# A change to a kernel

A Trainium2 kernel in raw Bass. Each change is traced through the code before it is run; then its result is given, and at the end why.

## The inputs

From the reference program:

~~~python
D_MODEL = 1024
BATCH = 1
SEQ = 256
DEPTH = 1
HEAD_DIM = 64
FOX_HEADS = 8
NSA_HEADS = 8
NSA_KV_HEADS = 2
CMP_BLOCK = 32
CMP_STRIDE = 16
CMP_HIDDEN = 256
SLC_BLOCK = 64
SLC_TOPK = 16
WINDOW = 512
Q_BLOCK = 128
N_GROUPS = 4
EXPERTS_PER_GROUP = 4
N_EXPERTS = N_GROUPS * EXPERTS_PER_GROUP
TOP_K_IN_GROUP = 2
D_EXPERT = 512
RMS_EPS = 1e-6
NEG_INF = -1e30
FORCE_SCORE = 1e4
FOX_W = FOX_HEADS * HEAD_DIM
NSA_W = NSA_HEADS * HEAD_DIM
NSA_KV_W = NSA_KV_HEADS * HEAD_DIM
IN_COLS = (FOX_W, FOX_W, FOX_W, FOX_HEADS,
           NSA_W, NSA_KV_W, NSA_KV_W, NSA_KV_W, NSA_KV_W, NSA_KV_W, NSA_KV_W, 3 * NSA_HEADS,
           D_MODEL, D_MODEL)
D_IN = sum(IN_COLS)
DEPTH_2 = 2
EXPAND = 2
MIX_WIDTH = EXPAND * D_MODEL
HG_WIDTH = MIX_WIDTH // 2
HG_HEAD_DIM = 128
HG_HEADS = HG_WIDTH // HG_HEAD_DIM
HG_CHUNK = 64
ATT_WIDTH = MIX_WIDTH - HG_WIDTH
ATT_HEAD_DIM = 64
ATT_HEADS = ATT_WIDTH // ATT_HEAD_DIM
ATT_KV_HEADS = max(1, ATT_HEADS // 8)
WINDOW_2 = 128
def setup_inputs(seed=0):
    out = dict(first_inputs(seed))
    for name, value in second_inputs(seed + 1).items():
        if name != "x":
            out[name + "_2"] = value
    return out
def setup_inputs(seed=0):
    import zlib
    import numpy as np
    out = dict(_drawn_inputs(seed))
    spreads = {}
    factors = {'norm_mix_g': 3.344,
     'fox_q_g': 8.0,
     'fox_k_g': 8.0,
     'nsa_q_g': 8.0,
     'nsa_k_g': 8.0,
     'cmp_k_pos': 3.819,
     'b_group': 22.898,
     'b_router': 30.946,
     'lb_param_2': 50.584,
     'sinks_2': 21.055,
     'cmp_v_pos': 5.132,
     'norm_ffn_g': 3.996,
     'g_pre_2': 4.814,
     'g_post_2': 7.105,
     'g_head_2': 7.11}
    for name, (base, spread) in spreads.items():
        noise = np.random.default_rng([zlib.crc32(name.encode()), seed]).standard_normal(out[name].shape)
        drawn = base * np.exp(spread * noise) if base else spread * noise
        out[name] = jnp.asarray(drawn.astype(out[name].dtype))
    for name, factor in factors.items():
        out[name] = (out[name] * factor).astype(out[name].dtype)
    return out
~~~

## The kernel

This version passes the check below. Parts that the changes do not touch are left out, as marked.

~~~python
from contextlib import ExitStack
import numpy as np
import concourse.bass as bass
from concourse import mybir
from concourse.alu_op_type import AluOpType as ALU
ACT = mybir.ActivationFunctionType
F32 = mybir.dt.float32
F32R = mybir.dt.float32r
U32 = mybir.dt.uint32
I32 = mybir.dt.int32
AX = mybir.AxisListType.X
P = 128
# ... lines 13 to 29 left out
PANEL = 4096
HALF = PANEL // 2
RING = 4
# ... lines 33 to 39 left out
N_PANELS = PN_L2 + LAYERS * L2_PANELS
Z5 = 288
PRM = {}
# ... lines 43 to 98 left out
class Piece:
    def __init__(self, number, load, part, cols, hi, lo, hi_count, lo_count, buf, free):
        self.number, self.load, self.part, self.cols = number, load, part, cols
        self.hi, self.lo, self.hi_count, self.lo_count = hi, lo, hi_count, lo_count
        self.buf, self.free = buf, free
def weight_pieces(halves):
    pieces, hi_n, lo_n = [], {"act": 0, "dve": 0}, {"dve": 0, "pool": 0}
    apart = {2 * (T_L2 + L2_TAKES * (l + 1)) - APART + i: PIECES + i for l in range(LAYERS) for i in range(APART)}
    used_by, turn = {}, 0
    for load, (_, cols, engines) in enumerate(halves):
        for part, (hi, lo) in enumerate(engines or ()):
            hi_n[hi] += 1
            lo_n[lo] += 1
            n = len(pieces)
            buf = apart.get(n, turn % PIECES)
            turn += n not in apart
            pieces.append(Piece(n, load, part, cols, hi, lo, hi_n[hi], lo_n[lo], buf, used_by.get(buf, -2) // 2 + 1))
            used_by[buf] = n
    assert len(pieces) == 2 * N_TAKES
    return pieces
def at_takes(table, jobs):
# ... lines 120 to 126 left out
    for take in table:
        def place(x):
            return order.index("turn_late" if x[0] == "turn" and x[1] in behind_weigh else x[0])
        mine = sorted((x for x in table[take] if x[0] in order), key=place)
        table[take] = [x for x in table[take] if x[0] not in order] + mine
def beside_block1():
# ... lines 133 to 142 left out
    table[30].insert(table[30].index(("compress", 2)), ("weigh_now", 7))
# ... lines 144 to 167 left out
    def wait_ge(self, sem, n):
        if n > self.seen.get(sem.name, 0):
            self.engine.wait_ge(sem, n)
            self.seen[sem.name] = n
# ... lines 172 to 183 left out
def build(nc, panels, x_in, prm_in, lay_in, pre_in, post_in, head_in, c1_in, c2_in, out):
    ctx = ExitStack()
    with ctx:
        V, A, T, G = nc.vector, nc.scalar, nc.tensor, nc.gpsimd
        pe, dve, act, pool, sp = Queue(T), Queue(V), Queue(A), Queue(G), Queue(nc.sync)
# ... lines 189 to 198 left out
        ring = sb("ring", RING * HALF)
# ... lines 200 to 242 left out
        def prmc(name, a=0, b=None):
            lo, hi = PRM[name]
            return prm[:, lo + a:(hi if b is None else lo + b)]
# ... lines 246 to 259 left out
        ntri = c1("ntri")
        fx, fsum = buf_b[:, 0:2 * P], buf_b[:, 2 * P:2 * P + S]
        cq = stat[:, 112:128].rearrange("p (a h) -> p a h", a=TT)
        ng = stat[:, 128:176].rearrange("p (a c h) -> p a c h", a=TT, c=3)
        kv2 = buf_c[:, 0:1024].rearrange("p (c g t) -> p c g t", c=2, g=2)
        blk = [buf_d[:, c * 1024:(c + 1) * 1024].rearrange("p (m g n) -> p m g n", m=16, g=2) for c in range(2)]
        kc_bd, vc_bd = buf_c[:, 1024:1088], buf_c[0:64, 1088:1216]
        Q, K, FG = gates[:, 0:2048], gates[:, 2048:4096], buf_d[:, :]
        level_mask = c2("level").bitcast(U32).rearrange("p (l t) -> p l t", l=LEVELS)
        def heads(c, n):
            return z3[:, :, c:c + n * HD].rearrange("p a (h d) -> p a h d", h=n)
        def operand(lo_col, n):
            return op_hi[:, lo_col:lo_col + n], op_lo[:, lo_col:lo_col + n]
        def sem(name):
            return ctx.enter_context(nc.semaphore(name))
        ld_first = sem("ld_first")
        ld_x, ld_x1, ld_prm, ld_c1, ld_lay, ld_c2, ld_pre, ld_post, st_out = (
            sem("ld_" + n) for n in ("x", "x1", "prm", "c1", "lay", "c2", "pre", "post", "out"))
        slot_ld = [sem(f"slot_ld{s}") for s in range(RING)]
        w_hi_done = {"act": sem("w_hi_act"), "dve": sem("w_hi_dve")}
        w_lo_done = {"dve": sem("w_lo_dve"), "pool": sem("w_lo_pool")}
        taken = sem("taken")
        tok_mm = sem("tok_mm")
        out_free = [sem("out_free0"), sem("out_free1")]
        dve_step, act_step, pool_step = sem("dve_step"), sem("act_step"), sem("pool_step")
        norm_sq, norm_ms, norm_rs, norm_x, norm_T, norm_hi, norm_lo = (
            sem("norm_" + n) for n in ("sq", "ms", "rs", "x", "T", "hi", "lo"))
        ffn_mm, ffn_sq, ffn_ms, ffn_rs, ffn_x, ffn_T, ffn_hi, ffn_lo = (
            sem("ffn_" + n) for n in ("mm", "sq", "ms", "rs", "x", "T", "hi", "lo"))
        x_new = sem("x_new")
        head_ms, head_rs, heads_done = sem("head_ms"), sem("head_rs"), sem("heads_done")
        side_T, side = sem("side_T"), sem("side")
        forget_x, forget_l, forget, forget_b = (sem("forget_" + n) for n in ("x", "l", "f", "b"))
        bound_x, bound_e, bounds = sem("bound_x"), sem("bound_e"), sem("bounds")
        route_w, route_hi, route_lo = sem("route_w"), sem("route_hi"), sem("route_lo")
        nsa_gate = sem("nsa_gate")
        gate_on, za_on = sem("gate_on"), sem("za_on")
        score_mm, score_in, score_max, score_p = (sem("score_" + n) for n in ("mm", "in", "max", "p"))
        turn_mm, turn_out, weighed = sem("turn_mm"), sem("turn_out"), sem("weighed")
        value_mm, value_out, value_hi = sem("value_mm"), sem("value_out"), sem("value_hi")
        cmp_mm, cmp_v, cmp_a, cmp_z, cmp_blk, cmp_ms, cmp_rs, cmp_n, cmp_s, cmp_f = (
            sem("cmp_" + n) for n in ("mm", "v", "a", "z", "blk", "ms", "rs", "n", "s", "f"))
        up_hi, up_lo, mix, mix_hi, mix_lo = (sem(n) for n in ("up_hi", "up_lo", "mix", "mix_hi", "mix_lo"))
        logit_mm, logit_T, route_mm, soft_in, soft_e, own, rank_mm, flagged, chosen, weights, sel_T, sel_out, row_mm, rows = (
            sem(n) for n in ("logit_mm", "logit_T", "route_mm", "soft_in", "soft_e", "own", "rank_mm", "flagged", "chosen", "weights",
                             "sel_T", "sel_out", "row_mm", "rows"))
        rs_hi, rs_lo, comb_mm, comb = sem("rs_hi"), sem("rs_lo"), sem("comb_mm"), sem("comb")
        xg_hi, xg_lo, gated, hidden, hid_T, hid_hi, hid_lo, group_out = (
            sem(n) for n in ("xg_hi", "xg_lo", "gated", "hidden", "hid_T", "hid_hi", "hid_lo", "group_out"))
        group_hi, back_mm = sem("group_hi"), sem("back_mm")
        f_ld, f_T, f_x, f_mm, f_gate, f_hid, f_turn, f_hidT, f_w, f_add = (
            sem("full_" + n) for n in ("ld", "T", "x", "mm", "gate", "hid", "turn", "hidT", "w", "add"))
        roped, swa_T, swa_q, swa_k = sem("roped"), sem("swa_T"), sem("swa_q"), sem("swa_k")
        qf_sig, qf_ready = sem("qf_sig"), sem("qf_ready")
        level_mm, level_qk, level_am, am_zero = sem("level_mm"), sem("level_qk"), sem("level_am"), sem("am_zero")
        cross_mm, upper, hg_mm, hg_out = sem("cross_mm"), sem("upper"), sem("hg_mm"), sem("hg_out")
        hg_ms, hg_rs, hg_done = (sem(n) for n in ("hg_ms", "hg_rs", "hg_done"))
        split_hi, split_lo = sem("split_hi"), sem("split_lo")
        back_T, back_hi, back_lo = sem("back_T"), sem("back_hi"), sem("back_lo")
        tail_mm, tail_sq, tail_y, tail_ms, tail_rs = (sem("tail_" + n) for n in ("mm", "sq", "y", "ms", "rs"))
        pre_sq, pre_ms, pre_rs, pre_x, pre_T, pre_hi, pre_lo = (
            sem("pre_" + n) for n in ("sq", "ms", "rs", "x", "T", "hi", "lo"))
        dv, ac, po = Steps(dve_step), Steps(act_step), Steps(pool_step)
        halves = weight_halves()
        pieces = weight_pieces(halves)
        beside = beside_block1()
        for l in range(LAYERS):
            beside.update(beside_layer(l))
        raw_at = [i for i, h in enumerate(halves) if h[2] is None]
        def hi_of(p):
            if p.buf >= PIECES:
                return w_apart[:, (p.buf - PIECES) * PIECE:(p.buf - PIECES + 1) * PIECE]
            return w_hi[:, p.buf * PIECE:p.buf * PIECE + p.cols]
        def lo_of(p):
            if p.buf >= PIECES:
                return w_apart[:, (p.buf - PIECES + APART) * PIECE:(p.buf - PIECES + APART + 1) * PIECE]
            return w_lo[:, p.buf * PIECE:p.buf * PIECE + p.cols]
        def raw_of(p):
            c = p.load % RING * HALF + p.part * PIECE
            return ring[:, c:c + p.cols]
# ... lines 340 to 346 stand in the diff
                return n
            l, r = divmod(t - T_L2, L2_TAKES)
            return min(n + min(APART, max(0, r - 56)), 2 * (T_L2 + L2_TAKES * (l + 1)) + 1)
        def tt(o, a, b, op):
            return V.tensor_tensor(o, a, b, op)
        def ts(o, a, s1, s2, op0, op1=None):
            return V.tensor_scalar(o, a, s1, s2, op0, op1) if op1 is not None else V.tensor_scalar(o, a, s1, None, op0)
        def rstd_in(o, ss, n):
            return V.tensor_scalar(o, ss, 1.0 / n, EPS, ALU.mult, ALU.add)
        def rstd_pow(o):
            e = minus_half[0:o.shape[0], 0:1]
            for _ in o.shape[2:]:
                e = e.unsqueeze(2)
            return G.tensor_tensor(o, o, e.to_broadcast(list(o.shape)), ALU.pow)
        def norm_at(a, k):
            b, n = (2 + k // 4, k % 4) if a else (4 + k // 2, k % 2)
            return ps[:, b, n * P:(n + 1) * P]
        def job_stats(job):
            b0 = 192 + 32 * (job % 2)
            mx, ng_, sm, ex, rec = (stat[:, b0 + 4 * i:b0 + 4 * i + 4] for i in range(5))
            return mx, ng_, sm, ex, rec
        def s_of(job):
            return s_buf[:, job % 2 * 768:(job % 2 + 1) * 768]
        def fox_rows(k):
            c = k % 2 * S
            return fox_hi[:, k * S:(k + 1) * S], fox_lo[k // 2][:, c:c + S]
        def att_rows(k, a):
            c = a * D + k * P
            return att_hi[:, c:c + P], att_lo[:, a, ZQA + k * P:ZQA + (k + 1) * P]
        def ends(job):
            return (job - L1_JOBS) % SWA_PAIRS - SWA_PAIRS + 2 if job >= L1_JOBS else -1
        def value_of(job):
            c = S if ends(job) == 1 else 0
            return ps[:, 6, c:c + S]
        def pt_of(job):
            return pt_buf[:, job % 2 * 768:(job % 2 + 1) * 768]
        def side_bank(n):
            return 3 if n == 1 else 7
        def feature_at(t0, t):
            return (t - t0) // 2 % 2, (t - t0) % 2
        place_r = [384]
        def small(n):
            place_r[0] += n
            return stat[:, place_r[0] - n:place_r[0]]
        def small3(n):
            return small(2 * n).rearrange("p (a n) -> p a n", a=TT)
        lg = small3(20)
        e16 = lg[:, :, 4:20].rearrange("p a (g j) -> p a g j", g=4)
        ge, gr, goh, gm, gi = small3(4), small(2), small3(4), small(2), small(2)
        goh2 = goh.rearrange("p a g -> p (a g)")
        rank, over, most, comb2 = small(8), small(4), small(1), small(32)
        wr3 = wr[:, :].rearrange("p (k n) -> p k n", k=KT)
        lg_T = buf_c[0:64, 0:TT * S]
        pg, ein, pe_, pr_, pn, oh1, m1, i1 = small(2), small3(4), small3(4), small(2), small3(4), small3(4), small(2), small(2)
        sel4 = small(32).rearrange("p (a g j) -> p a g j", a=TT, g=4)
        pn2, oh2, m2, i2, msum, smx = small3(4), small3(4), small(2), small(2), small(2), small(2)
        assert place_r[0] <= 704
        comb_g = stat[:, 704:768]
        first = c1("first").unsqueeze(1).to_broadcast([P, TT, 4])
        sel = sel_r[:, :].bitcast(F32)
        rows_in = gates[:, :]
        rin = rows_in.rearrange("p (g k n) -> p k g n", g=4, k=KT)
        sg, hid = buf_c[:, 1024:2048], buf_d[:, 0:1024]
        pick_hi, pick_lo = zin_r[:, 0:TT * D], zin_r[:, TT * D:2 * TT * D]
        full_x, full_w, full_g, full_hT = zin[:, 4096:5120], gates[:, :], buf_d[:, 1024:1536], buf_d[:, 1536:2048]
        full_h, full_c = buf_c[:, 0:512], zin[:, 6144:6176]
        full_order = [(e, m) for e in range(N_EXP) for m in range(3)]
        def lay_of(l, a, b):
            return lay[:, l * PL_W + a:l * PL_W + b]
        def q_of(j):
            return Q[:, j * 1024:(j + 1) * 1024]
        def k_of(j):
            return K[:, j * 1024:(j + 1) * 1024]
        def am_of(j):
            return buf_c[:, j * 1024:(j + 1) * 1024].rearrange("p (n t) -> p n t", n=8)
        def expert_take(r):
            for kind, starts in (("gate", GATE_AT), ("up", UP_AT), ("down", DOWN_AT)):
                for j, r0 in enumerate(starts):
                    if r0 <= r < r0 + 4:
                        return kind, j, r - r0
        def sp_program():
            sp.wait_ge(ld_first, 16)
# ... lines 429 to 443 stand in the diff
            for a in range(TT):
                sp.wait_ge(x_new, 14 + 2 * a)
                nc.sync.dma_start(out[0, a * P:(a + 1) * P, :], x3[:, a, :]).then_inc(st_out, 16)
            sp.wait_ge(st_out, 32)
        def pe_program():
            def mm3(o, l, r, start, stop):
                T.matmul(o, l[0], r[0], start=start, stop=False)
                T.matmul(o, l[0], r[1], start=False, stop=False)
                return T.matmul(o, l[1], r[0], start=False, stop=stop)
            def turn128(o, a, n=P):
                return T.transpose(o, a, ident[0:n, 0:n])
            def weights_of(t, h=1):
                two = pieces[2 * t:2 * t + 2]
                for p in two[:h + 1]:
                    pe.wait_ge(w_lo_done[p.lo], p.lo_count)
                return [(hi_of(p), lo_of(p)) for p in two]
            def norm_turns(a):
                for k in range(KT):
                    pe.wait_ge(norm_x, 2 * a + k // 4 + 1)
                    m = turn128(norm_at(a, k), scr[:, a * D + k * P:a * D + (k + 1) * P])
                    if k % 2 and (a == 0 or k % 4 == 3):
                        m.then_inc(norm_T, 1)
            def rows_ready(n, k, a):
                if n == 0:
                    pe.wait_ge(norm_lo, 8 * a + k + 1)
                else:
                    pe.wait_ge(pre_lo, 4 * (n - 2) + 2 * a + k // 4 + 1)
            def token_half(w, i, a, cols, per, n, uses):
                ks = 2 * per
                if i == 0:
                    pe.wait_ge(out_free[a], uses)
                for j in range(ks):
                    k = ks * i + j
                    rows_ready(n, k, a)
                    c = j % per * cols
                    m = mm3(ps[:, a, 0:cols], (hi3[:, k, a * P:(a + 1) * P], lo3[:, k, a * P:(a + 1) * P]),
                            tuple(x[:, c:c + cols] for x in w[j // per]), k == 0, k == KT - 1)
                if a == 0 and ks * (i + 1) == KT:
                    m.then_inc(tok_mm, 1)
                if a == 1:
                    m.then_inc(taken, 1)
            def token_take(t, i, cols, per, n, uses):
                w = weights_of(t)
                for a in range(TT):
                    token_half(w, i, a, cols, per, n, uses)
            def pre_turns(l, a):
                for c in range(2):
                    pe.wait_ge(pre_x, 4 * l + 2 * a + c + 1)
                    for i in range(4):
                        o = a * D + (4 * c + i) * P
                        m = turn128(ps[:, 4 + 2 * a + c, i * P:(i + 1) * P], scr[:, o:o + P])
                    m.then_inc(pre_T, 1)
            def first_panel(l, t0, uses):
                for i in range(4):
                    if i == 3 and l == 0:
                        pre_turns(l, 1)
                    token_half(weights_of(t0 + i), i, 0, PIECE, 1, 2 + l, uses)
                if l:
                    pre_turns(l, 1)
                for i in range(4):
                    token_half(weights_of(t0 + i), i, 1, PIECE, 1, 2 + l, uses)
            def last_takes(l, t0):
                def product(a, k, h):
                    w = weights_of(t0 + k - KT + 6, h)
                    pe.wait_ge(back_lo, 4 * l + k // 2 + 1)
                    return mm3(ps[:, 4 + 2 * a + h, :], (hi3[:, k, a * P:(a + 1) * P], lo3[:, k, a * P:(a + 1) * P]),
                               w[h], False, k == KT - 1)
                for h in range(2):
                    for k in range(KT - 6, KT):
                        m = product(0, k, h)
                    m.then_inc(tail_mm, 1)
                if l + 1 < LAYERS:
                    for k in range(KT - 6, KT - 1):
                        product(1, k, 0)
                        product(1, k, 1).then_inc(taken, 1)
                    pre_turns(l + 1, 0)
                    product(1, KT - 1, 0).then_inc(tail_mm, 1)
                    product(1, KT - 1, 1).then_inc(taken, 1)
                    return
                for h in range(2):
# ... lines 524 to 574 left out
            def scores(job):
# ... lines 576 to 580 left out
                elif job < L1_JOBS:
# ... lines 582 to 595 left out
                for a, lo, n in ((1, 0, S), (0, S, P)):
                    for e in range(2):
                        half = slice(e * HD, (e + 1) * HD)
                        m = T.matmul(ps[:, 2 + e, lo:lo + n], q(a)[half, :], k[half, 0:n], start=True, stop=plain)
                    if plain:
                        continue
                    for e in range(2):
                        half = slice(e * HD, (e + 1) * HD)
                        head = ident[half, e * HD + job:e * HD + job + 1].to_broadcast([HD, P])
                        m = T.matmul(ps[:, 2 + e, lo:lo + n], head, fsum[half, 0:n], start=False, stop=True)
# ... lines 606 to 613 left out
            def values(job):
# ... lines 615 to 618 left out
                elif job < L1_JOBS:
# ... lines 620 to 629 left out
            def compress(step):
# ... lines 631 to 638 left out
                elif step == 2:
                    return
                elif step < 5:
# ... lines 642 to 644 left out
                    for load in raw_at[2 * h:2 * h + 2]:
                        pe.wait_ge(*landed(load))
                        w1.append(ring[:, load % RING * HALF:(load % RING + 1) * HALF].rearrange("p (m n) -> p m n", m=8))
# ... lines 648 to 652 left out
                elif step == 5:
# ... lines 654 to 656 left out
                elif step == 6:
# ... lines 658 to 665 left out
                elif step == 7:
                    pe.wait_ge(cmp_n, 1)
                    m = turn128(ps[0:64, 7, 0:64], scr[0:64, 768:832], 64)
                elif step == 8:
# ... lines 670 to 674 left out
                elif step < 11:
# ... lines 676 to 686 left out
                m.then_inc(cmp_mm, 1)
# ... lines 688 to 977 left out
            for t in range(T_MOE, T_L2):
# ... lines 979 to 981 left out
                if t - T_MOE in SELECT_AT:
                    select_turns(SELECT_AT.index(t - T_MOE))
# ... lines 984 to 987 left out
            for l in range(LAYERS):
# ... lines 989 to 992 left out
                for t in range(t0 + 4, t0 + L_ATT):
# ... lines 994 to 996 left out
                    elif r < L_ZA:
                        token_take(t, r - L_KV, 256, 2, 2 + l, uses + 2)
                    elif r < L_IH:
# ... lines 1000 to 1014 left out
        def dve_program():
            fed = [0]
            def feed(n):
                for p in pieces[fed[0]:n]:
                    if p.hi == "dve":
                        dve.wait_ge(*landed(p.load, p.part))
                        dve.wait_ge(taken, p.free)
                        V.tensor_copy(hi_of(p), raw_of(p)).then_inc(w_hi_done["dve"], 1)
                    if p.lo == "dve":
                        dve.wait_ge(w_hi_done[p.hi], p.hi_count)
                        tt(lo_of(p), raw_of(p), hi_of(p).bitcast(F32), ALU.subtract).then_inc(w_lo_done["dve"], 1)
# ... lines 1026 to 1145 left out
            def scores_out(job):
# ... lines 1147 to 1152 left out
                if job < FOX_JOBS:
                    dve.wait_ge(side, 5)
                    for a, lo, n in ((1, 0, S), (0, S, P)):
                        for e in range(2):
                            c = slice(e * 384 + lo, e * 384 + lo + n)
                            i = V.scalar_tensor_tensor(sc[:, c], ps[:, 2 + e, lo:lo + n], cq[:, a, 2 * job + e:2 * job + e + 1],
                                                       c1("causal")[:, c], ALU.add, ALU.add)
                elif job < L1_JOBS:
# ... lines 1161 to 1180 left out
            def weigh(job):
# ... lines 1182 to 1195 left out
                for e in range(2):
                    for a, lo, n in ((0, S, P), (1, 0, S)):
                        c = slice(e * 384 + lo, e * 384 + lo + n)
                        m = ts(sc[:, c], sc[:, c], rec[:, 2 * a + e:2 * a + e + 1], None, ALU.mult)
                m.then_inc(weighed, 1)
            def values_out(job):
                o = value_of(job)
                dve.wait_ge(value_mm, job + (2 if ends(job) == 0 else 1))
                if job < FOX_JOBS:
                    hi, lo = fox_rows(job)
                    dve.wait_ge(value_hi, job + 1)
                    tt(lo, o, hi.bitcast(F32), ALU.subtract).then_inc(value_out, 1)
# ... lines 1208 to 1254 left out
            def compress(step):
                if step in (0, 1):
                    dve.wait_ge(cmp_mm, step + 1)
# ... lines 1258 to 1261 left out
                elif step == 2:
# ... lines 1263 to 1272 left out
                elif step == 5:
                    dve.wait_ge(cmp_mm, 5)
                    V.tensor_copy(scr[:, 512:768], ps[:, 7, 0:256]).then_inc(cmp_v, 1)
                elif step == 6:
                    kcn, sq, ss = scr[0:64, 768:832], scr[0:64, 832:896], stat[0:64, 288:289]
                    dve.wait_ge(cmp_mm, 6)
# ... lines 1279 to 1289 left out
                elif step == 7:
                    dve.wait_ge(cmp_mm, 7)
# ... lines 1292 to 1295 left out
                elif step == 8:
# ... lines 1297 to 1299 left out
                    dve.wait_ge(cmp_mm, 8)
# ... lines 1301 to 1305 left out
                elif step >= 11:
                    a = step - 11
                    dst = z3[:, a, ZNQ:ZNQ + 512]
                    dve.wait_ge(cmp_mm, step)
# ... lines 1310 to 1764 left out
        def act_program():
# ... lines 1766 to 1768 left out
            def feed(n):
                for p in pieces[fed[0]:n]:
                    if p.hi == "act":
                        act.wait_ge(*landed(p.load, p.part))
# ... lines 1773 to 1800 left out
            def scores_out(job):
# ... lines 1802 to 1804 left out
                for c, lo, n in ((2, 0, S), (3, 384, S), (0, S, P), (1, 640, P)):
                    i = A.activation(sc[:, lo:lo + n], sc[:, lo:lo + n], ACT.Exp, bias=ng_[:, c:c + 1],
# ... lines 1807 to 1852 left out
            def compress(step):
                if step == 4:
                    act.wait_ge(side, 9)
                    act.wait_ge(cmp_mm, step)
                    A.activation(scr[:, 0:256], ps[:, 7, 0:256], ACT.Gelu_apprx_tanh).then_inc(cmp_a, 1)
                elif step == 8:
                    act.wait_ge(cmp_s, 1)
                    A.activation(scr[:, 1024:1536], scr[:, 1024:1536], ACT.Exp).then_inc(cmp_a, 1)
                elif step in (9, 10):
                    a = step - 9
                    act.wait_ge(cmp_f, 1)
                    act.wait_ge(cmp_mm, step)
# ... lines 1865 to 1902 left out
            def expert_out(t):
# ... lines 1904 to 1921 left out
                if t - T_MOE in SELECT_AT:
                    n = SELECT_AT.index(t - T_MOE)
# ... lines 1924 to 1929 left out
            def full_pass():
                for a in range(TT):
# ... lines 1932 to 1935 left out
                    for n, (e, m) in enumerate(full_order):
                        o, n_e = a * len(full_order) + n, a * N_EXP + e
                        act.wait_ge(f_mm, o)
                        for h in range(2):
                            nc.scalar.dma_start(full_w[:, h * HALF:(h + 1) * HALF],
                                                panels[2 * (PN_MOE + 3 * e + m) + h]).then_inc(f_ld, 16)
# ... lines 1942 to 1945 left out
                        elif m == 1:
# ... lines 1947 to 2011 left out
            nc.scalar.dma_start(ring[:, 0:HALF // 2], panels[halves[0][0], :, 0:HALF // 2]).then_inc(ld_first, 16)
            nc.scalar.dma_start(ring[:, HALF // 2:HALF], panels[halves[0][0], :, HALF // 2:HALF]).then_inc(slot_ld[0], 16)
# ... lines 2014 to 2076 left out
            for l in range(LAYERS):
# ... lines 2078 to 2087 left out
                for t in range(t0, t0 + L2_TAKES - 3):
                    ahead(t)
                    r = t - t0
                    if r in (3, 7, 9, 37, 41):
                        c, n = {3: (ZQA, 512), 7: (ZQA + 512, 512), 9: (ZKA, 256), 37: (ZI, 512), 41: (ZI + 512, 512)}[r]
                        if r > 3:
                            act.wait_ge(tok_mm, tok + (7, 9, 37, 41).index(r) + 2)
# ... lines 2095 to 2097 left out
                    elif L_ZA <= r < L_QF and (r - L_ZA) % 2:
# ... lines 2099 to 2102 left out
                    elif L_QF <= r < L_IH and (r - L_QF) % 2:
# ... lines 2104 to 2108 left out
                    elif r in (45, 49):
# ... lines 2110 to 2130 left out
        def pool_program():
            fed = [0]
            def feed(n):
                for p in pieces[fed[0]:n]:
                    if p.lo == "pool":
                        pool.wait_ge(w_hi_done[p.hi], p.hi_count)
                        G.tensor_tensor(lo_of(p), raw_of(p), hi_of(p).bitcast(F32),
                                        ALU.subtract).then_inc(w_lo_done["pool"], 1)
# ... lines 2139 to 2272 left out
def lay_out(x):
# ... lines 2274 to 2300 left out
    for l in range(LAYERS):
# ... lines 2302 to 2306 left out
        kv = np.concatenate([ka, va], 1).reshape(KT, P, 256).transpose(1, 0, 2).reshape(P, HALF)
        pan += cols(qa) + [np.concatenate([kv, np.zeros((P, HALF), w2.dtype)], 1)]
# ... lines 2309 to 2312 left out
    panels = np.stack(pan)
    assert panels.shape[0] == N_PANELS
    panels = np.ascontiguousarray(panels.reshape(N_PANELS, P, 2, HALF).transpose(0, 2, 1, 3)).reshape(-1, P, HALF)
# ... lines 2316 to 2336 left out
    return {"panels": panels, "x": g["x"], "head": head, "prm": prm, "lay": lay, "pre": g["g_pre_2"], "post": g["g_post_2"]}
# ... lines 2338 to 2351 left out
~~~

## The check

Each version is built for the chip and then run in the instruction-level simulator with its race detector on. The run must end, and the outputs must be finite and agree with the reference within bounds. A version can fail by a data race, a semaphore race, a deadlock, NaN or inf, wrong values, a read of memory that it has not written, or a refusal by the build. The simulator fills memory that was never written with NaN and refuses most reads of bytes that still belong to an earlier tile.

## Change 1, to the kernel above

~~~diff
--- before.py
+++ after.py
@@ -340,7 +340,7 @@
         def landed(load, part=3):
             if load == 0 and part < 2:
                 return ld_first, 16
-            return slot_ld[load % RING], 16 * (load // RING + 1)
+            return slot_ld[load % RING], 32 * (load // RING + 1) - 16 * (load % RING == 0)
         def fed_at(t):
             n = 2 * t + AHEAD
             if t < T_L2:
@@ -429,15 +429,17 @@
             for load, (index, _, _) in enumerate(halves):
                 if load == 0:
                     continue
-                before = load - RING
-                if before in raw_at:
-                    sp.wait_ge(cmp_mm, 3 + raw_at.index(before) // 2)
-                elif before >= 0:
-                    for p in pieces:
-                        if p.load == before:
-                            sp.wait_ge(w_lo_done[p.lo], p.lo_count)
-                s = load % RING
-                nc.sync.dma_start(ring[:, s * HALF:(s + 1) * HALF], panels[index]).then_inc(slot_ld[s], 16)
+                before, s = load - RING, load % RING
+                for q in range(2):
+                    if before in raw_at:
+                        sp.wait_ge(cmp_mm, 3 + raw_at.index(before) // 2)
+                    elif before >= 0:
+                        for p in pieces:
+                            if p.load == before and p.part // 2 == q:
+                                sp.wait_ge(w_lo_done[p.lo], p.lo_count)
+                    c = s * HALF + q * (HALF // 2)
+                    nc.sync.dma_start(ring[:, c:c + HALF // 2],
+                                      panels[index, :, q * (HALF // 2):(q + 1) * (HALF // 2)]).then_inc(slot_ld[s], 16)
                 if load == 1:
                     nc.sync.dma_start(x3[:, 1, :], x_in[0, P:S, :]).then_inc(ld_x1, 16)
                     nc.sync.dma_start(prm[:, :], prm_in).then_inc(ld_prm, 16)
~~~

### Trace

1. The diff, in order.
 - Hunk 1: `landed` returns `slot_ld[load % RING], 32 * (load // RING + 1) - 16 * (load % RING == 0)`; it was `16 * (load // RING + 1)`. Load 0 with `part < 2` still returns `ld_first, 16`.
 - Hunk 2: in `sp_program` each ring load after load 0 becomes two DMAs of `HALF // 2` = 1024 columns. Each adds 16 to the same `slot_ld[s]`.
 - The reuse wait is also split. DMA q waits only for pieces with `p.part // 2 == q`. For raw loads both halves wait on the same `cmp_mm` value.

2. Shapes and addresses. HALF = 2048, so q = 0 covers slot columns 0:1024 and q = 1 covers 1024:2048. The source is `panels[index, :, 0:1024]` or `1024:2048`, and the destination is `ring[:, c:c + 1024]`. With slot 3, q = 1, c = 6144 + 1024 = 7168 and the end is 8192 = RING * HALF. `panels` is laid out by `reshape(-1, P, HALF)`, so the three-index slice has shape 128 by 1024 on both sides. This is in bounds and legal for the sync queue. No new space is used.

3. Do the pieces divide at column 1024? `raw_of` begins at `p.part * PIECE`. PIECE is in omitted lines. The startup code supports 512: `landed` puts parts 0 and 1 of load 0 under `ld_first`, whose DMA fills `ring[:, 0:HALF // 2]`, and the other DMA fills the rest under `slot_ld[0]`. Parts 0 and 1 are therefore in the first half and parts 2 and 3 in the second. `p.part // 2 == q` matches that division.

4. Totals of the semaphores. Slot 1: load 1 brings 32 and `landed(1)` is 32; load 5 brings 64 and `landed(5)` is 64. Slot 0: load 0 brings only 16, through the scalar queue's second-half DMA, and `landed(0, 2)` is 32 - 16 = 16. Load 4 brings the total to 48 and `landed(4)` is 64 - 16 = 48. Load 8 gives 80 and 80. At the last load the same formula holds, because every later load adds exactly 32. No wait asks for more than arrives.

5. Two DMAs now share one semaphore. Can a wait pass with one of them still partial? The Trainium skill's DMA page warns of that for two DMAs in flight on one semaphore. Inside load 5 the wait is for 64, the sum of everything issued up to q = 1 of load 5. Only full completion of both DMAs meets it, provided load 9 has added nothing yet. Load 9, q = 0, waits for `w_lo_done` of parts 0 and 1 of load 5. Those pieces' hi copies had waited for 64, so both halves of load 5 had landed before load 9 can increment. The value 64 is full and stable by then, and the data is protected in the steady state.

6. The same question for raw loads. `compress` waits `landed(load)` with the default part 3, hence for both halves, before it uses the ring view. The sync queue waits for `cmp_mm` 3 or more before either half of the replacement. The second wait at q = 1 is skipped by `seen`, and is covered by the first on the same queue. That closes.

7. Is the second half of a slot overwritten while still read? For load 5, q = 1 waits for the lo counts of load 1's parts 2 and 3. Each lo subtraction waits for its hi copy through `w_hi_done[p.hi]`, so the last raw reader is the lo operation. The writes for q = 0 touch only columns 0:1024, whose lo readers are parts 0 and 1. No overwrite comes from the split of columns itself.

8. Load 0 is the exception: does step 5's argument hold there? The scalar queue issues `ring[:, 0:HALF // 2]` with `.then_inc(ld_first, 16)` and then `ring[:, HALF // 2:HALF]` with `.then_inc(slot_ld[0], 16)`. Parts 0 and 1 of load 0 wait for `ld_first` only. Their completion shows nothing about the second DMA. The skill's DMA page says completion is not FIFO per issuing engine.

9. Loop of the sync queue: load 1, 2 and 3 have `before` = -3, -2, -1, so they are issued freely. At load 4, `before` = 0, s = 0. With q = 0 the waits are `w_lo_done` of load 0's parts 0 and 1. Then `ring[:, 0:1024]` is loaded with +16 on `slot_ld[0]`. With q = 1 the waits are for parts 2 and 3.

10. The consumers of load 0's parts 2 and 3 wait for `slot_ld[0] >= 16` on whichever of `act` and `dve` makes hi. At this point two increments of 16 can meet that wait: the scalar queue's second-half DMA, and load 4's q = 0 DMA on the sync queue. Partial increments of both can also add to 16.

11. Does another wait order them? `sp.wait_ge(ld_first, 16)` covers the first half only. The lo of part 1 is preceded in its feeder by hi and lo of parts 0 and 1; `feed` walks pieces in order and does hi, then lo, of each. None of those steps waits for `slot_ld[0]`. Loads 1 to 3 use other semaphores, and the sync loop does not wait for them. Nothing visible puts load 4's first increment after the wait for 16 or after the second DMA of load 0.

12. The earlier code waited at load 4 for all pieces of load 0, parts 2 and 3 included. Those had waited for `slot_ld[0] >= 16`, so load 4's increment came strictly after. That edge is gone for q = 0. The data consequence would be a read of `ring[:, 1024:2048]` before it landed, a follow-on of the same semaphore ambiguity.

13. Deadlock? q = 0 waits for a subset of the former waits, q = 1 for the rest, and counts rise in piece order. Load 4's q = 1 needs parts 2 and 3 of load 0, which need only the scalar queue's DMA. No cycle appears.

14. Weighing. Counts, addresses and steady-state reuse close. The uncovered place is slot 0's first reuse, where an increment from the sync queue is unordered with a wait for 16 meant for the scalar queue's DMA. In simulated time the old DMA probably lands first, so values would probably be right; the missing order is structural and is what a race detector reports. The forecast is a semaphore race on `slot_ld[0]`.

Verdict before the run: it fails with a semaphore race (chance of passing: 13 in 100).

### Result

The version failed with a semaphore race.

~~~text
SemaphoreRace: SP (I-98) increments semaphore 110:slot_ld0 from 16 to 32 and is not ordered after Activation (I-12309)'s wait for it >= 16, which can be met by Activation (I-12294) (incremented it to 16) and also by this update: on hardware the wait may pass after either.
~~~

## Trying a fix

Steps 10 to 12 found this fault: Activation (I-12309) waits for 16 on slot_ld0, Activation (I-12294) supplies it, and SP (I-98) is load 4's q = 0 DMA. The repair orders load 4 after that supply by waiting for `landed(0)`.

~~~diff
--- before.py
+++ after.py
@@ -431,4 +431,6 @@
                     continue
                 before, s = load - RING, load % RING
+                if before == 0:
+                    sp.wait_ge(*landed(0))
                 for q in range(2):
                     if before in raw_at:
~~~

The sync queue now waits for 16 on `slot_ld[0]`, so its first increment follows the only one that the old wait counted, whichever consumer waits later. Later loads get this order through pieces that waited for both halves, and those that replace raw loads get it through `cmp_mm`. The scalar DMA is issued at startup, so a deadlock is unlikely, and no total changes. The left-out users of the ring and its semaphores remain the risk. Chance of passing: 88 in 100.

The patched version passed the check.

The pass confirms that the race on `slot_ld[0]` is gone and that no second fault shows; the patched version was not run on a chip. The patch cures the fault and keeps both halves of the split. It gives up only the chance for load 4's first DMA to start before the second half of load 0 has landed. The printed code shows no other slot with the fault, since load 0 alone splits its halves over two semaphores.

## Why change 1 failed

An increment that a `>=` wait did not count is safe when it is ordered after that wait, or after the increments that the wait counted. The message reports the first order missing, and the patch supplies the second. Before the change, load 4 waited for the lo counts of all parts of load 0. Parts 2 and 3 among them had waited for 16 on `slot_ld[0]` first. The hi copies of every later load's pieces wait for both halves together, so the lo counts of parts 0 and 1 are enough there.

A chip is exposed too. The Trainium skill's DMA page says increments of two DMAs in flight on one semaphore can meet a wait early, with stale data observed in one test program. This kernel's stale read is not run.

The trace in hindsight. The trace's forecast was right. Step 10 decided it, with step 12 naming the lost edge.

Step 11 is false where it says "`feed` walks pieces in order and does hi, then lo, of each": the dve `feed` does each only under `p.hi == "dve"` or `p.lo == "dve"`, and the pool `feed` does only lo, behind `w_hi_done`. The conclusion stands, since `landed` sends parts 0 and 1 to `ld_first`.

The pass of the patched version settles the doubt of step 5 for the checker. Step 3 inferred PIECE from the startup DMAs. Step 14's guess about landing order agrees with the increment to 16 in the simulated run.

To carry over. When one load becomes two DMAs on a shared semaphore and the reuse wait is split with them, check the first load separately: if its halves signal different semaphores, one half's completion no longer orders the next increment after the other half's wait, or after the increment which that wait counts.
